# A change to a kernel

A Trainium2 kernel in raw Bass. Each change is traced through the code before it is run; then its result is given, and at the end why.

## The inputs

From the reference program:

~~~python
D_MODEL = 1024
BATCH = 1
SEQ = 1024
DEPTH = 1
DEC_BATCH = 8
DEC_SEQ = 1
PAST_LEN = 1024
PAGE_SIZE = 128
DA_HEADS = 4
DA_QK_DIM = 64
DA_V_DIM = 2 * DA_QK_DIM
FX_HEADS = 8
FX_DIM = 64
DA_Q_COLS = DA_HEADS * 2 * DA_QK_DIM
DA_K_COLS = DA_HEADS * 2 * DA_QK_DIM
DA_V_COLS = DA_HEADS * DA_V_DIM
FX_COLS = FX_HEADS * FX_DIM
D_IN = DA_Q_COLS + DA_K_COLS + DA_V_COLS + 3 * FX_COLS + FX_HEADS
MIX_WIDTH = DA_HEADS * DA_V_DIM + FX_HEADS * FX_DIM
D_FF = 2816
CONV_W = 3
ROPE_THETA = 10000.0
Q_BLOCK = 128
NORM_EPS = 1e-6
kernel_name = "hymba_diff_fox_convffn_step"
_drawn_inputs = setup_inputs
def setup_inputs(seed: int = 0) -> dict:
    key = jax.random.key(seed)
    ks = iter(jax.random.split(key, 40))
    f32 = jnp.float32
    nrm = lambda shape, s=1.0: jax.random.normal(next(ks), shape, f32) * s
    n_pages = PAST_LEN // PAGE_SIZE
    n_pool = (DEC_BATCH * n_pages * 5) // 4
    perm = jax.random.permutation(next(ks), n_pool)[:DEC_BATCH * n_pages]
    page_table = perm.reshape(DEC_BATCH, n_pages).astype(jnp.int32)
    return {
        "x_prompt": nrm((BATCH, SEQ, D_MODEL)),
        "x_sample": nrm((DEC_BATCH, DEC_SEQ, D_MODEL)),
        "cache_diff_k": nrm((DEPTH, n_pool, PAGE_SIZE, DA_HEADS, 2 * DA_QK_DIM)),
        "cache_diff_v": nrm((DEPTH, n_pool, PAGE_SIZE, DA_HEADS, DA_V_DIM)),
        "cache_fox_k": nrm((DEPTH, n_pool, PAGE_SIZE, FX_HEADS, FX_DIM)),
        "cache_fox_v": nrm((DEPTH, n_pool, PAGE_SIZE, FX_HEADS, FX_DIM)),
        "cache_fox_logf": jax.nn.log_sigmoid(3.0 + nrm((DEPTH, n_pool, PAGE_SIZE, FX_HEADS))),
        "state_ffn_conv": nrm((DEPTH, DEC_BATCH, CONV_W - 1, D_FF)),
        "page_table": page_table,
        "attn_pre_g": 1.0 + nrm((DEPTH, D_MODEL), 0.02),
        "w_in": nrm((DEPTH, D_MODEL, D_IN), D_MODEL ** -0.5),
        "b_f": 3.0 + nrm((DEPTH, FX_HEADS), 0.1),
        "lam_q1": nrm((DEPTH, DA_QK_DIM), 0.1),
        "lam_k1": nrm((DEPTH, DA_QK_DIM), 0.1),
        "lam_q2": nrm((DEPTH, DA_QK_DIM), 0.1),
        "lam_k2": nrm((DEPTH, DA_QK_DIM), 0.1),
        "subln_g": 1.0 + nrm((DEPTH, DA_V_DIM), 0.02),
        "w_o": nrm((DEPTH, MIX_WIDTH, D_MODEL), MIX_WIDTH ** -0.5),
        "attn_post_g": 1.0 + nrm((DEPTH, D_MODEL), 0.02),
        "ffn_pre_g": 1.0 + nrm((DEPTH, D_MODEL), 0.02),
        "w_gate": nrm((DEPTH, D_MODEL, D_FF), D_MODEL ** -0.5),
        "w_up": nrm((DEPTH, D_MODEL, D_FF), D_MODEL ** -0.5),
        "conv_w": nrm((DEPTH, CONV_W, D_FF), CONV_W ** -0.5),
        "conv_b": nrm((DEPTH, D_FF), 0.02),
        "w_down": nrm((DEPTH, D_FF, D_MODEL), D_FF ** -0.5),
        "ffn_post_g": 1.0 + nrm((DEPTH, D_MODEL), 0.02),
    }
def setup_inputs(seed=0):
    import zlib
    import numpy as np
    out = dict(_drawn_inputs(seed))
    spreads = {}
    factors = {'lam_q2': 8.0,
     'subln_g': 3.59,
     'attn_post_g': 3.51,
     'ffn_pre_g': 2.781,
     'conv_b': 5.025,
     'ffn_post_g': 16.997,
     'cache_fox_logf': 2.99}
    for name, (base, spread) in spreads.items():
        noise = np.random.default_rng([zlib.crc32(name.encode()), seed]).standard_normal(out[name].shape)
        drawn = base * np.exp(spread * noise) if base else spread * noise
        out[name] = __import__('jax').numpy.asarray(drawn.astype(out[name].dtype))
    for name, factor in factors.items():
        out[name] = (out[name] * factor).astype(out[name].dtype)
    return out
~~~

## The kernel

This version passes the check below. Parts that the changes do not touch are left out, as marked.

~~~python
import math
from contextlib import ExitStack
import numpy as np
import concourse.bass as bass
from concourse import mybir
F32 = mybir.dt.float32
F32R = mybir.dt.float32r
BF16 = mybir.dt.bfloat16
I32 = mybir.dt.int32
ALU = mybir.AluOpType
ACT = mybir.ActivationFunctionType
AX = mybir.AxisListType.X
P = 128
D = 1024
KC = D // P
SEQ = 1024
NT = SEQ // P
# ... lines 18 to 23 left out
MAPS = 8
HD = 64
# ... lines 26 to 31 left out
NEG = -1e37
THETA = 10000.0
LO_ROW = 32
# ... lines 35 to 38 left out
C_ID, C_MASK, C_SUFFIX, C_ONES, C_HM, C_SELB, C_SIGN, C_ROPE, C_SELH = (
# ... lines 40 to 61 left out
        at = C_ROPE + t * P
# ... lines 63 to 66 left out
        for row in (0, LO_ROW, HD, HD + LO_ROW):
# ... lines 68 to 72 left out
    def at(self, off, name, cols, dt=F32):
        assert off + (2 if dt == BF16 else 4) * cols <= 212800, (name, off + 4 * cols)
        key = (off, name, cols, dt)
        if key not in self.made:
            self.made[key] = self._make(off, name, cols, dt)
        return self.made[key]
# ... lines 79 to 81 left out
def view(tensor, **dims):
    names = list(dims)
    return tensor[:, :].rearrange("p (%s) -> p %s" % (" ".join(names), " ".join(names)),
                             **{n: dims[n] for n in names[:-1]})
# ... lines 86 to 97 left out
R_ROPE = R_ZS - 4 * (KC * P + (NT + 1) * P)
R_TMP = R_ROPE - 8 * GRP
def project(nc, io, place):
# ... lines 101 to 132 left out
    sem = lambda n: io["ctx"].enter_context(nc.semaphore("a_" + n))
    consts_in, ssq_done, ms_done, rstd_done = map(sem, ["consts_in", "ssq_done", "ms_done", "rstd_done"])
# ... lines 135 to 169 left out
    with nc.Block() as block:
        @block.sync
        def _(sp):
# ... lines 173 to 235 left out
        def _(pool):
# ... lines 237 to 257 left out
        def _(act):
# ... lines 259 to 298 left out
            for j, (i, t) in enumerate(steps):
# ... lines 300 to 309 left out
                else:
                    act.wait_ge(stored[slot], 16 * ((i * NT + t) // 2))
                    act.activation(zst[:, slot, :], bank, ACT.Copy).then_inc(evac, 1)
# ... lines 313 to 330 left out
                if (i, t) == (5, 1):
                    act.wait_ge(f_step, 3)
                    act.activation(f_sb[:, 72:144], f_sb[:, 72:144], ACT.Exp).then_inc(f_step, 1)
                    act.wait_ge(f_step, 4)
                    act.activation(f_sb[:, 144:216], f_sb[:, 72:144], ACT.Ln, bias=1.0).then_inc(f_step, 1)
# ... lines 336 to 344 left out
        def _(dve):
            dve.wait_ge(consts_in, 64)
            def lo_part(t):
                n = P if t < NT else DB
                for half in range(2):
# ... lines 350 to 352 left out
                    if t < NT:
                        hi, dst = ht_hi_f[:, sl, t * P:t * P + n], ht_lo[:, sl, t * P:t * P + n]
                    else:
                        hi, dst = hsp[:, sl, 0:n].bitcast(F32), hsp[:, sl, LO_ROW:LO_ROW + n]
                    if t == NT:
                        dve.tensor_tensor(ht_lo[:, sl, SEQ:], src, ht_hi_f[:, sl, SEQ:], ALU.subtract)
                    dve.tensor_tensor(dst, src, hi, ALU.subtract).then_inc(lo_done, 1)
            def norm(t):
# ... lines 361 to 364 left out
                dve.scalar_tensor_tensor(xn[0:n, t % 2, :], x_sb[t % XS][0:n, :], rstd[0:n, t:t + 1], g_bc[0:n, :],
                                         ALU.mult, ALU.mult).then_inc(xn_done, 1)
# ... lines 367 to 374 left out
            dve.tensor_tensor(wf_lo, wf_raw, wf_hi.bitcast(F32), ALU.subtract).then_inc(wf_done, 1)
            def w_split(q):
# ... lines 377 to 379 left out
                dve.tensor_tensor(w_lo[sl], raw[:, q % RAW, :, :], w_hi[sl].bitcast(F32), ALU.subtract).then_inc(w_lo_done, 1)
# ... lines 381 to 384 left out
            for j, (i, t) in enumerate(steps):
# ... lines 386 to 389 left out
                if uses_zraw(i, t):
# ... lines 391 to 394 left out
                    if t == NT:
                        ins = dve.tensor_tensor(zs[0:DB, blk, :], PS[0:DB, j % 4, :], src, ALU.add)
# ... lines 397 to 403 left out
                    if is_rope(i, t):
# ... lines 405 to 409 left out
                        dve.tensor_tensor(t1, src.rearrange("p (m c) -> p m c", c=HD), cos, ALU.mult).then_inc(rope_step, 1)
                        dve.tensor_tensor(t2[:, :, 0, :], xv[:, :, 1, :], sin[:, :, 0:HD // 2], ALU.mult).then_inc(rope_step, 1)
                        dve.tensor_tensor(t2[:, :, 1, :], xv[:, :, 0, :], sin[:, :, HD // 2:HD], ALU.mult).then_inc(rope_step, 1)
# ... lines 413 to 423 left out
                if (i, t) == (0, NT):
# ... lines 425 to 429 left out
                    dve.tensor_tensor(f_sb[:, 0:72].rearrange("p (t h) -> p t h", h=MAPS),
                                      f_sb[:, 144:216].rearrange("p (t h) -> p t h", h=MAPS),
                                      b_f.rearrange("p (a h) -> p a h", a=1).to_broadcast([P, NS, MAPS]),
                                      ALU.add).then_inc(f_step, 1)
                    dve.wait_ge(f_step, 2)
                    dve.scalar_tensor_tensor(f_sb[:, 72:144], f_sb[:, 0:72], -1.0, f_sb[:, 0:72], ALU.mult, ALU.min).then_inc(f_step, 1)
                if (i, t) == (5, 2):
                    dve.wait_ge(f_step, 5)
                    dve.scalar_tensor_tensor(f_sb[:, 0:72], f_sb[:, 0:72], 0.0, f_sb[:, 144:216], ALU.min, ALU.subtract).then_inc(f_step, 1)
                for g in pages_at.get(steps[j - 1] if j else None, []):
                    dve.wait_ge(mult_done, g + 1)
                    dve.tensor_reduce(scores[:, :].rearrange("p (k g m) -> p k g m", k=2, m=MAPS)[:, :, g, :], kpage[:, g % KP, :].rearrange("p (k m c) -> p k m c", k=2, c=HD),
                                      AX, ALU.add).then_inc(red_done, 1)
        @block.tensor
        def _(pe):
            pe.wait_ge(consts_in, 64)
# ... lines 446 to 487 left out
def value_pages(io, place):
# ... lines 489 to 494 left out
    def load(sp, g):
        page = sp.value_load(io["pt_sb"][0:1, g:g + 1], min_val=0, max_val=NPOOL - 1)
        for kind, cache in enumerate((io["c_dv"], io["c_fv"])):
            sp.dma_start(slot(g)[:, kind * GRP:(kind + 1) * GRP], cache[bass.ds(page * P, P), :]).then_inc(vp_in[g % VP][0], 16)
    return slot, vp_in, load
def decode_constants(io, place):
    consts = place.at(R_ROPE, "consts", C_ROPE - C_SUFFIX)
    lamv = view(place.at(R_TMP, "lam_vectors", 6 * HD), v=6, n=HD)
    if "d_consts_in" not in io:
        io["d_consts_in"] = io["ctx"].enter_context(io["nc"].semaphore("d_consts_in"))
    def load(sp):
        sp.dma_start(consts[:, :], io["consts"][:, C_SUFFIX:C_ROPE]).then_inc(io["d_consts_in"], 16)
        for n, name in enumerate(("lam_q1", "lam_k1", "lam_q2", "lam_k2")):
            sp.dma_start(lamv[:, n, :], io[name].to_broadcast([P, HD])).then_inc(io["d_consts_in"], 16)
    return consts, lamv, io["d_consts_in"], load
def attention_inputs(io, place):
    o = R_WO
    qk = view(place.at(o, "qk_rows", 2 * 2 * NT * P), s=2, a=2, t=NT, n=P); o += 16 * NT * P
    o += 16 * NT * P
    vr = view(place.at(o, "v_rows", 2 * NT * P), s=2, t=NT, n=P); o += 8 * NT * P
# ... lines 515 to 521 stand in the diff
    def load_constants(sp):
        src = io["consts"][:, C_ID:C_ID + 2 * P].rearrange("(h p) (a n) -> p a h n", h=2, a=2)
# ... lines 524 to 537 stand in the diff
    scores = place.at(R_SCORES, "scores", 2 * DB * PAGES * MAPS)
    sc5 = scores[:, :].rearrange("p (k b n m) -> p k b n m", k=2, b=DB, m=MAPS)
    sck = scores[:, :].rearrange("p (k c) -> p k c", k=2)
    f_sb = place.at(R_F, "f_tmp", 3 * (NT + 1) * MAPS)
    lf = view(place.at(R_LF, "lf_pages", DB * PAGES * MAPS), b=DB, n=PAGES * MAPS)
    small = place.at(R_SMALL, "small", 64)
    vpage, vp_in, load_value_page = value_pages(io, place)
    o = 4 * 4 * 2 * GRP
    epad = view(place.at(o, "e_pad", 2 * DB * PAGES * HD), k=2, g=DB * PAGES, c=HD); o += 8 * DB * PAGES * HD
    consts, lamv, consts_in, _ = decode_constants(io, place)
    suffix, ones = consts[:, 0:P], consts[:, P:2 * P]
    hm = consts[:, C_HM - C_SUFFIX:C_HM - C_SUFFIX + GRP]
    selb = consts[:, C_SELB - C_SUFFIX:C_SELB - C_SUFFIX + DB]
    sgn = consts[:, C_SIGN - C_SUFFIX:C_SIGN - C_SUFFIX + 2]
# ... lines 552 to 566 left out
    sem = lambda n: io["ctx"].enter_context(nc.semaphore("d_" + n))
    zeroed, v_step, fb_done, mt_done, nm_done, e_done, lc_done = map(
        sem, ["zeroed", "v_step", "fb_done", "mt_done", "nm_done", "e_done", "lc_done"])
    pads_ready, padded, sel_done, lam_step = map(sem, ["pads_ready", "padded", "sel_done", "lam_step"])
    v_used = sem("v_used")
    diag8 = ident[0:DB, 0:DB].rearrange("p (k b m) -> p k b m", k=1, m=1).to_broadcast([DB, 2, DB, MAPS])
    with nc.Block() as block:
        @block.sync
        def _(sp):
# ... lines 576 to 579 left out
            load_constants, load_unit = attention_inputs(io, place)[-2:]
# ... lines 581 to 587 left out
        def _(pool):
            pool.memset(epad[:, :, :, :], 0.0).then_inc(zeroed, 1)
        @block.scalar
        def _(act):
            act.wait_ge(lam_step, 3)
            act.activation(lsum, lsum, ACT.Exp).then_inc(lam_step, 1)
            act.wait_ge(v_step, io["D_SUB"])
            act.activation(scores[:, :], scores[:, :], ACT.Exp).then_inc(e_done, 1)
            act.wait_ge(v_step, io["D_PN"])
            act.activation(npad[0:DB, :], npad[0:DB, :], ACT.Exp).then_inc(e_done, 1)
            act.wait_ge(zeroed, 1)
            act.wait_ge(e_done, 2)
            for b in range(DB):
                act.activation(epad[:, 1, b * PAGES:(b + 1) * PAGES, b * MAPS:(b + 1) * MAPS], sc5[:, 1, b, :, :], ACT.Copy).then_inc(padded, 1)
        @block.vector
        def _(dve):
            count = [0]
            def step(ins):
                ins.then_inc(v_step, 1)
                count[0] += 1
                dve.wait_ge(v_step, count[0])
            dve.wait_ge(consts_in, 80)
# ... lines 610 to 622 left out
            for n in range(2):
                dve.tensor_tensor(lamv[:, 4 + n, :], lamv[:, 2 * n, :], lamv[:, 2 * n + 1, :], ALU.mult).then_inc(lam_step, 1)
            dve.wait_ge(lam_step, 2)
            dve.tensor_reduce(lsum, lamv[:, 4:6, :], AX, ALU.add).then_inc(lam_step, 1)
# ... lines 627 to 669 left out
        def _(pe):
            pe.wait_ge(consts_in, 80)
# ... lines 672 to 677 left out
            pe.matmul(FB.rearrange("p (b n m) -> p b n m", b=DB, m=MAPS), ones[0:DB, :],
                      lfpad[0:DB, :].rearrange("p (b n m) -> p b n m", b=DB, n=1).to_broadcast([DB, DB, PAGES, MAPS]),
                      start=False, stop=True, skip_group_check=True).then_inc(fb_done, 1)
            pe.wait_ge(v_step, io["D_M1"])
            pe.transpose(MT[:, 0:P], m1[:, :], ident[:, :]).then_inc(mt_done, 1)
            pe.matmul(MC[:, 0:1], npad[0:DB, :], ones[0:DB, 0:1], start=True, stop=True).then_inc(mt_done, 1)
            pe.wait_ge(v_step, io["D_DIAG"])
            pe.matmul(NM[:, 0:P], ones, diag[:, :], start=True, stop=True).then_inc(nm_done, 1)
            pe.wait_ge(v_step, io["D_L"])
            pe.matmul(LC[:, 0:1], m1[:, :], ones[:, 0:1], start=True, stop=False)
            pe.matmul(LC[:, 0:1], npad[0:DB, :], ones[0:DB, 0:1], start=False, stop=True).then_inc(lc_done, 1)
            pe.wait_ge(padded, 2 * DB)
            for k, g in enumerate((VA, VF)):
                pe.matmul(DOUT[k * HD:(k + 1) * HD, :], npad[0:DB, k * HD:(k + 1) * HD], zs[0:DB, g, :], start=True, stop=False,
                          skip_group_check=True)
            for g in range(DB * PAGES):
                loaded, before = vp_in[g % VP]
                pe.wait_ge(loaded, before + 32 * (g // VP + 1))
                for k in range(2):
                    ins = pe.matmul(DOUT[k * HD:(k + 1) * HD, :], epad[:, k, g, :], vpage(g)[:, k * GRP:(k + 1) * GRP],
                                    start=False, stop=(g == DB * PAGES - 1), skip_group_check=True)
                ins.then_inc(v_used, 1)
            pe.wait_ge(v_step, io["D_GATED"])
            for k, dst in ((0, OD), (1, OF)):
                ins = pe.matmul(dst[0:DB, :], selb[k * HD:(k + 1) * HD, :], gated[k * HD:(k + 1) * HD, :], start=True, stop=True)
# ... lines 703 to 706 left out
def attend(nc, io, place):
# ... lines 708 to 712 left out
    kt = view(place.at(o, "k_t", 2 * SEQ), s=2, n=SEQ); o += 8 * SEQ
    qt = view(place.at(o, "q_t", 2 * SEQ), s=2, n=SEQ); o += 8 * SEQ
    at = view(place.at(o, "a_t", 3 * 2 * SEQ), s=3, m=2, k=NT, q=P); o += 24 * SEQ
    asum = view(place.at(o, "a_sum", 2 * SEQ), s=2, n=SEQ); o += 8 * SEQ
    ot = view(place.at(o, "o_transposed", 2 * P), s=2, q=P); o += 8 * P
    assert o <= R_ID
# ... lines 719 to 730 stand in the diff
    lft, csum, ones = probs[0:MAPS, 0, :], probs[0:MAPS, 1, :], probs[0:MAPS, 5, :]
# ... lines 732 to 737 stand in the diff
        sem, ["max_done", "exp_done", "l_step", "a_ready", "pv_done", "pv_copy", "back_done", "o_done"])
    UNITS = 8
    NJ = UNITS * NT
    unit = lambda J: J // NT
    tile = lambda J: J % NT
    fox = lambda J: J >= 4 * NT
    PREP = (("k", 0), ("k", 1), ("q", 0), ("q", 1))
    blocks_of = lambda t: [(c, min(4, t + 1 - c)) for c in range(0, t + 1, 4)]
    def prep_at(J):
        u, n = unit(J) + 1, tile(J) - 4
        return (u,) + PREP[n] if n >= 0 and u < UNITS else None
    turns = [(None, u, kind, half) for u, (kind, half) in ((0, p) for p in PREP)]
    for J in range(NJ + 2):
        if J < NJ and prep_at(J):
            turns.append((None,) + prep_at(J))
        if J >= 2:
            turns += [(J - 2, m, c, nblk) for m in range(1 + fox(J - 2)) for c, nblk in blocks_of(tile(J - 2))]
# ... lines 755 to 759 left out
    t_end = [1 + max(n for n, b in enumerate(turns) if b[0] == J) for J in range(NJ)]
    p_end = [1 + max(n for n, b in enumerate(turns) if b[0] is None and b[1] == u) for u in range(UNITS)]
    s_bank, s_free, at_bank, last_in = [], [], 0, [0] * 4
    for J in range(NJ):
        w = 2 * (tile(J) // 4 + 1)
        s_bank.append(at_bank)
        s_free.append(max(last_in[at_bank:at_bank + w]))
        last_in[at_bank:at_bank + w] = [J + 1] * w
        at_bank = (at_bank + w) % 4
    def s_psum(J, m):
        n = (tile(J) + 1) * P
        w = tile(J) // 4 + 1
        first = s_bank[J] + m * w
        return PS[:, first:first + w, :].rearrange("p b c -> p (b c)")[:, 0:n]
# ... lines 774 to 783 stand in the diff
                sp.dma_start(wo_raw[:, 4 * s:4 * s + 4, :], io["w_o"].rearrange("(k p) n -> p k n", p=P)[:, 4 * s:4 * s + 4, :]).then_inc(wo_in, 16)
# ... lines 785 to 791 stand in the diff
            eng.wait_ge(t_done, n + 1)
            if J is None:
                _, u, kind, half = turns[n]
                if u >= 2:
                    for m in range(2):
                        eng.wait_ge(qk_done[m], NT * (u - 1))
                copy((kt, qt)[kind == "q"][:, u % 2, half * 512:half * 512 + 512], PS[:, 4 + n % 2, :]).then_inc(done, 1)
            else:
                _, m, c, nblk = turns[n]
                if J >= 3:
                    eng.wait_ge(pv_done, J - 2)
                copy(at[:, J % 3, m, c:c + nblk, :], PS[:, 4 + n % 2, 0:nblk * P].rearrange("p (k q) -> p k q", q=P)).then_inc(done, 1)
# ... lines 804 to 812 stand in the diff
                    if on_act[b]:
                        kind = turns[b][2]
                        evacuate(act, lambda dst, src: act.activation(dst, src, ACT.Copy, scale=SCALE if kind == "q" else 1.0), act_evac, b)
                    b += 1
            turned(len(PREP))
            for J in range(NJ + 4):
# ... lines 819 to 830 stand in the diff
                    K = J - 3
                    act.wait_ge(pv_done, K + 1)
                    if K >= 4 * NT + 2:
                        act.wait_ge(back_done, K - 4 * NT - 1)
                    act.activation(ot[:, K % 2, :], PS[:, 6 + K % 2, 0:P], ACT.Copy).then_inc(pv_copy, 1)
        @block.vector
        def _(dve):
            b = 0
            steps = [0, 0]
            def step(n, s, ins):
                ins.then_inc(s, 1)
                steps[n] += 1
                dve.wait_ge(s, steps[n])
# ... lines 844 to 857 stand in the diff
                    if not on_act[b]:
# ... lines 859 to 869 stand in the diff
                dve.wait_ge(exp_done, 2 * J + 2)
                if fox(J):
                    dve.reciprocal(st[:, 4:6], st[:, 2:4]).then_inc(l_step, 1)
                    steps[1] += 1
                    return
                step(1, l_step, dve.reciprocal(st[:, 4:6], st[:, 2:4]))
                step(1, l_step, dve.scalar_tensor_tensor(st[:, 6:7], st[:, 2:3], neg_lam, st[:, 5:6], ALU.mult, ALU.mult))
                if J >= 2:
                    dve.wait_ge(t_done, t_end[J - 2])
                p0 = 2 * (J % 3)
                dve.scalar_tensor_tensor(asum[:, J % 2, 0:n], probs[:, p0 + 1, 0:n], st[:, 6:7], probs[:, p0, 0:n],
                                         ALU.mult, ALU.add).then_inc(a_ready, 1)
            def rows_out(J):
                u, t = unit(J), tile(J)
                src = PS[:, 6 + J % 2, P:2 * P]
                dst, l_r = o_all[:, t, u * P:(u + 1) * P], stat[:, J % 8, 4:6]
                if fox(J):
                    dve.wait_ge(back_done, J - 4 * NT + 1)
                    dve.wait_ge(l_step, l_count[J])
                    dve.tensor_tensor(dst.rearrange("p (m c) -> p m c", m=2), src.rearrange("p (m c) -> p m c", m=2),
                                      l_r.rearrange("p (m c) -> p m c", c=1).to_broadcast([P, 2, HD]), ALU.mult).then_inc(o_done, 1)
                else:
                    dve.wait_ge(pv_done, J + 1)
                    dve.tensor_scalar(dst, src, l_r[:, 0:1], None, ALU.mult).then_inc(o_done, 1)
            l_count = [2 * J + 2 if not fox(J) else 8 * NT + J - 4 * NT + 1 for J in range(NJ)]
            turned(len(PREP))
            for J in range(NJ + 4):
# ... lines 897 to 905 left out
                if 2 <= J < NJ + 2:
                    turned(t_end[J - 2])
        @block.tensor
        def _(pe):
            b = 0
# ... lines 911 to 917 stand in the diff
                        pe.wait_ge(act_evac, act_count[b - 1])
                    else:
                        pe.wait_ge(dve_evac, dve_count[b - 1])
                return PS[:, 4 + b % 2, :]
            def prep(u, kind, half):
                nonlocal b
                if (kind, half) == PREP[0]:
                    pe.wait_ge(load_in[u % 2], 16 * 3 * (u // 2 + 1))
                dst = bank()
                for c in range(4):
                    ins = pe.transpose(dst[:, c * P:(c + 1) * P], qk_rows[:, u % 2, (kind == "q") + 0, 4 * half + c, :], ident[:, :])
                ins.then_inc(t_done, 1)
                b += 1
            def scores(J):
                u, t = unit(J), tile(J)
                if t == 0:
# ... lines 934 to 961 stand in the diff
                if fox(J):
                    pe.wait_ge(exp_done, 2 * J + 2)
                else:
                    pe.wait_ge(a_ready, J + 1)
                for m in range(1 + fox(J)):
                    src = probs[:, 2 * (J % 3) + m, :] if fox(J) else asum[:, J % 2, :]
                    for c, nblk in blocks_of(t):
# ... lines 969 to 971 left out
                        ins.then_inc(t_done, 1)
                        b += 1
            def pv(J):
                u, t = unit(J), tile(J)
                pe.wait_ge(act_evac, act_count[t_end[J]])
                pe.wait_ge(dve_evac, dve_count[t_end[J]])
                if J >= 2:
                    pe.wait_ge(o_done, J - 1)
                if fox(J):
                    for k in range(t + 1):
                        for m in range(2):
                            c = slice(m * HD, (m + 1) * HD)
# ... lines 984 to 1015 left out
def ffn_weights(io, place):
# ... lines 1017 to 1027 left out
    def split_hi(act, q):
        act.wait_ge(raw_in[q % 2], 16 * (q // 2 + 1))
        act.activation(w_hi[:, q % WR, :, :], raw[:, q % 2, :, :], ACT.Copy).then_inc(gu_hi, 1)
    def split_lo(pool, q):
        pool.wait_ge(gu_hi, q + 1)
        pool.tensor_tensor(w_lo[:, q % WR, :, :], raw[:, q % 2, :, :], w_hi[:, q % WR, :, :].bitcast(F32), ALU.subtract).then_inc(gu_lo, 1)
    return w_hi, w_lo, gu_lo, load, split_hi, split_lo
def merge(nc, io, place):
# ... lines 1036 to 1053 left out
    sem = lambda n: io["ctx"].enter_context(nc.semaphore("c_" + n))
    sub_in, consts_in, consts_done, zeroed, w_hi_done, w_lo_done = map(sem, ["sub_in", "consts_in", "consts_done", "zeroed", "w_hi_done", "w_lo_done"])
    x_in = [sem("x_in0"), sem("x_in1")]
    x2_stored = [sem("x2_stored0"), sem("x2_stored1")]
    a_sq, a_rstd, a_norm, pool_step, t_done, t_hi, t_lo, b_done = map(
        sem, ["a_sq", "a_rstd", "a_norm", "pool_step", "t_done", "t_hi", "t_lo", "b_done"])
    y_sq, y_rstd, y_scaled, x2_done, x2_sq, x2_rstd, h_done = map(
        sem, ["y_sq", "y_rstd", "y_scaled", "x2_done", "x2_sq", "x2_rstd", "h_done"])
# ... lines 1062 to 1074 left out
    A, Y, X = 0, 16, 20
    with nc.Block() as block:
        @block.sync
        def _(sp):
            sp.dma_start(g_sub[:, :], io["subln_g"].to_broadcast([P, P])).then_inc(sub_in, 16)
            sp.dma_start(g_post[:, :], io["attn_post_g"].to_broadcast([P, D])).then_inc(consts_in, 16)
            sp.dma_start(g_pre[:, :], io["ffn_pre_g"].to_broadcast([P, D])).then_inc(consts_in, 16)
            for t in range(NS + 1):
                if t == NT:
                    sp.wait_ge(t_done, a_batch[NT - 1] + 2)
# ... lines 1085 to 1098 left out
        def _(pool):
            n_step = 0
            def rstd(t, cs, width, done):
                nonlocal n_step
                n = rows(t)
                pool.tensor_scalar(st[0:n, 1, cs], st[0:n, 0, cs], 1.0 / width, EPS, ALU.mult, ALU.add).then_inc(pool_step, 1)
# ... lines 1105 to 1124 left out
        def _(act):
            b = 0
            def hi(t):
                nonlocal b
                n = rows(t)
                for half in range(2):
                    act.wait_ge(t_done, b + 1)
                    src = PS[:, 4 + b % 4, 0:4 * n].rearrange("p (k n) -> p k n", n=n)
                    act.activation(ht_hi[:, 4 * half:4 * half + 4, t * P:t * P + n], src, ACT.Copy).then_inc(t_hi, 1)
                    b += 1
            def a_squares(v):
                n = rows(v)
                for k in range(4):
# ... lines 1138 to 1142 left out
                    act.activation(junk[0:n, 1, 0:P], attn(v)[:, k * P:(k + 1) * P], ACT.Square, accum_out=st[0:n, 0, c:c + 1]).then_inc(a_sq, 1)
            for v in range(2):
                a_squares(v)
            for k in range(KC):
                act.activation(w_hi[:, k, :], w_raw[:, k, :], ACT.Copy).then_inc(w_hi_done, 1)
# ... lines 1148 to 1150 left out
            for t in range(NS + 2):
                u = t - 1
                if 0 <= u < NS:
# ... lines 1154 to 1159 left out
                    act.activation(junk[0:n, 0, :], y_of(u), ACT.Square, accum_out=st[0:n, 0, Y + u % 2:Y + u % 2 + 1]).then_inc(y_sq, 1)
# ... lines 1161 to 1175 left out
        def _(dve):
            b = 0
            def lo(t):
# ... lines 1179 to 1231 left out
        def _(pe):
# ... lines 1233 to 1274 left out
def ffn(nc, io, place):
# ... lines 1276 to 1293 left out
    stat = view(place.at(o, "stat", 4 * 16), k=4, c=16); o += 256
# ... lines 1295 to 1297 left out
    bias = cst[:, :, 2 * DB + 3]
# ... lines 1299 to 1307 left out
    sem = lambda n: io["ctx"].enter_context(nc.semaphore("e_" + n))
# ... lines 1309 to 1319 left out
    t_done, y_sq, y_step, y_rstd, n_done, out_early, out_late = map(
        sem, ["t_done", "y_sq", "y_step", "y_rstd", "n_done", "out_early", "out_late"])
# ... lines 1322 to 1336 left out
    with nc.Block() as block:
        @block.sync
        def _(sp):
# ... lines 1340 to 1343 left out
            def load_unit(q):
# ... lines 1345 to 1376 left out
        def _(pool):
# ... lines 1378 to 1394 left out
            for t in range(NS):
# ... lines 1396 to 1399 left out
                pool.tensor_tensor(stat[0:n, 2, t:t + 1], stat[0:n, 1, t:t + 1], stat[0:n, 3, t:t + 1], ALU.pow).then_inc(y_rstd, 1)
                if 1 <= t <= EARLY:
# ... lines 1402 to 1404 left out
                    pool.tensor_tensor(out[:, u % OS, :], out[:, u % OS, :], xr[:, u % OS, :], ALU.add).then_inc(out_early, 1)
        @block.scalar
        def _(act):
# ... lines 1408 to 1412 left out
            for f in range(FC + 2):
                if 2 * f + 2 < 2 * FC:
                    hi_unit(2 * f + 2)
                if f < FC:
# ... lines 1417 to 1422 left out
                    for i in range(3):
                        act.activation(gb[:, f % 2, 2 + i * THIRD:2 + (i + 1) * THIRD], PS[:, GATE_BANKS[i], 0:THIRD], ACT.Copy).then_inc(g_evac, 1)
                if 2 * f + 3 < 2 * FC:
                    hi_unit(2 * f + 3)
                for q in down_halves(f):
# ... lines 1428 to 1432 left out
                    act.activation(wd_parts(q // 4)[0][:, q // 2 % 2, q % 2 * 512:q % 2 * 512 + 512], wd_raw[:, q % 2, :], ACT.Copy).then_inc(wdh, 1)
# ... lines 1434 to 1439 left out
                act.activation(cbuf[:, f % 2, :], gb[:, f % 2, 2:2 + TOK], ACT.Identity, bias=bias[:, f:f + 1], scale=taps[2][:, f:f + 1]).then_inc(c_init, 1)
# ... lines 1441 to 1445 left out
                act.activation(a_hi[:, f % 4, :], cbuf[:, f % 2, :], ACT.Copy).then_inc(a_hi_done, 1)
            for n in range(6):
                w = min(4, FC - 4 * n) * P
                act.wait_ge(tt_done, n + 1)
                act.activation(tail_rows[0:DB + 2, 4 * n * P:4 * n * P + w], PS[0:DB + 2, 4 + n % 2, 0:w], ACT.Copy).then_inc(tt_copy, 1)
            for t in range(NS):
                n = rows(t)
                act.wait_ge(t_done, t + 1)
                if t:
                    act.wait_ge(y_sq, t)
                act.activation(sq[0:n, :], y_of(t), ACT.Square, accum_out=stat[0:n, 0, t:t + 1]).then_inc(y_sq, 1)
        @block.vector
        def _(dve):
            def norm(t):
# ... lines 1460 to 1463 left out
                dve.scalar_tensor_tensor(out[0:n, t % OS, :], y_of(t), stat[0:n, 2, t:t + 1], g_post[0:n, :], ALU.mult, ALU.mult).then_inc(n_done, 1)
                if t >= EARLY:
                    dve.wait_ge(n_done, t + 1)
                    dve.wait_ge(x2_in[t % OS], 16 * (t // OS + 1))
                    dve.tensor_tensor(out[0:n, t % OS, :], out[0:n, t % OS, :], xr[0:n, t % OS, :], ALU.add).then_inc(out_late, 1)
            def sums(g):
                for n in range(PER):
# ... lines 1471 to 1482 left out
                    else:
                        dve.tensor_tensor(dst, src, dst, ALU.add).then_inc(acc_done, 1)
# ... lines 1485 to 1487 left out
            for f in range(FC):
                c, g = cbuf[:, f % 2, :], gb[:, f % 2, :]
                dve.wait_ge(c_init, f + 1)
                for j, back in ((1, 1), (0, 2)):
                    s = conv_step if j else conv_done
                    dve.scalar_tensor_tensor(c[:, 0:SEQ], g[:, 2 - back:2 - back + SEQ], taps[j][:, f:f + 1], c[:, 0:SEQ],
                                             ALU.mult, ALU.add).then_inc(s, 1)
                    dve.scalar_tensor_tensor(c[:, SEQ:], state[:, f, :, j], taps[j][:, f:f + 1], c[:, SEQ:],
                                             ALU.mult, ALU.add).then_inc(s, 1)
# ... lines 1497 to 1500 left out
                for i in range(3):
                    cols = slice(i * THIRD, (i + 1) * THIRD)
                    dve.tensor_tensor(c[:, cols], PS[:, UP_BANKS[i], 0:THIRD], c[:, cols], ALU.mult).then_inc(mul_done, 1)
# ... lines 1504 to 1509 left out
        def _(pe):
            def unit(q):
                f, up = divmod(q, 2)
                s = q % WR
                pe.wait_ge(gu_lo, q + 1)
                for i in range(3):
                    if f:
                        pe.wait_ge((g_evac, mul_done)[up], 3 * (f - 1) + i + 1)
                    if q == 0 and i < 2:
                        continue
                    ins = ffn_product(pe, PS, (GATE_BANKS, UP_BANKS)[up][i], w_hi, w_lo, ht_hi, ht_lo, s, i)
                ins.then_inc((gate_done, up_done)[up], 1)
            def turn(t):
# ... lines 1523 to 1534 left out
                ins.then_inc(t_done, 1)
# ... lines 1536 to 1577 left out
_SHAPES = {
# ... lines 1579 to 1582 left out
    "lam_q1": (1, HD), "lam_k1": (1, HD), "lam_q2": (1, HD), "lam_k2": (1, HD), "subln_g": (1, P),
# ... lines 1584 to 1586 left out
_OUTS = [("y", (1, SEQ, D)), ("ys", (DB, 1, D)), ("o_dk", (1, 1, SEQ, 4, P)), ("o_dv", (1, 1, SEQ, 4, P)),
         ("o_fk", (1, 1, SEQ, 8, HD)), ("o_fv", (1, 1, SEQ, 8, HD)), ("o_flf", (1, 1, SEQ, 8)),
         ("o_conv", (1, 1, 2, FF)), ("o_sdk", (1, DB, 1, 4, P)), ("o_sdv", (1, DB, 1, 4, P)),
         ("o_sfk", (1, DB, 1, 8, HD)), ("o_sfv", (1, DB, 1, 8, HD)), ("o_sflf", (1, DB, 1, 8)),
         ("o_sconv", (1, DB, 2, FF))]
_FLAT = {"y": (SEQ, D), "ys": (DB, D), "o_dk": (SEQ, GRP), "o_dv": (SEQ, GRP), "o_fk": (SEQ, GRP),
         "o_fv": (SEQ, GRP), "o_flf": (SEQ, MAPS), "o_conv": (2, FF), "o_sdk": (DB, GRP), "o_sdv": (DB, GRP),
         "o_sfk": (DB, GRP), "o_sfv": (DB, GRP), "o_sflf": (DB, MAPS), "o_sconv": (DB, 2, FF)}
_ALIAS = {"x": "x_prompt", "xs": "x_sample", "c_dk": "cache_diff_k", "c_dv": "cache_diff_v",
          "c_fk": "cache_fox_k", "c_fv": "cache_fox_v", "c_lf": "cache_fox_logf"}
def build(nc, io):
    with ExitStack() as ctx:
        io["ctx"], io["nc"] = ctx, nc
        place = Place(nc, 16544)
        io["PS"] = ctx.enter_context(nc.psum_tensor("PS", [P, 8, 512], F32))
# ... lines 1602 to 1607 stand in the diff
            phase(nc, io, place)
PHASES = [project, decode, attend, merge, ffn]
def kernel(**inputs):
    import concourse.bacc as _bacc
    from concourse.bass_utils import run_bass_kernel_spmd as _run
    nc = _bacc.Bacc("TRN2", target_bir_lowering=False, num_devices=1)
    arrays, io = {}, {}
    for name, shape in _SHAPES.items():
        a = np.ascontiguousarray(inputs[name]).reshape(shape)
        arrays[f"in_{name}"] = a
        io[name] = nc.dram_tensor(f"in_{name}", a.shape, mybir.dt.from_np(a.dtype), kind="ExternalInput").ap()
    consts = shape_constants()
    arrays["in_consts"] = consts
    io["consts"] = nc.dram_tensor("in_consts", consts.shape, F32, kind="ExternalInput").ap()
    for short, name in _ALIAS.items():
        io[short] = io[name]
    for name, _ in _OUTS:
        io[name] = nc.dram_tensor(f"out_{name}", _FLAT[name], F32, kind="ExternalOutput").ap()
# ... lines 1626 to 1628 left out
~~~

## The check

Each version is built for the chip and then run in the instruction-level simulator with its race detector on. The run must end, and the outputs must be finite and agree with the reference within bounds. A version can fail by a data race, a semaphore race, a deadlock, NaN or inf, wrong values, a read of memory that it has not written, or a refusal by the build. The simulator fills memory that was never written with NaN and refuses most reads of bytes that still belong to an earlier tile.

## Change 1, to the kernel above

~~~diff
--- before.py
+++ after.py
@@ -515,7 +515,6 @@
     probs = view(place.at(o, "probs", 6 * SEQ), s=6, n=SEQ); o += 24 * SEQ
     assert o <= R_ZS
     craw = probs[:, 2, 0:4 * P].rearrange("p (a h n) -> p a h n", a=2, h=2)
-    selraw = probs[:, 3, :]
     if "b_load_in" not in io:
         io["b_load_in"] = [io["ctx"].enter_context(io["nc"].semaphore(f"b_{n}")) for n in ("load_in0", "load_in1", "consts_in")]
     *load_in, consts_in = io["b_load_in"]
@@ -524,14 +523,13 @@
         for m in range(2):
             for h in range(2):
                 sp.dma_start(craw[m * HD:(m + 1) * HD, :, h, :], src[:, :, h, :]).then_inc(consts_in, 16)
-        sp.dma_start(selraw, io["consts"][:, C_SELH:C_SELH + MAPS * P]).then_inc(consts_in, 16)
     def load_unit(sp, u, parts=(0, 1, 2)):
         q, c, kc = io["q_dram"], u * P, u % 4 * P
         k, v = (io["o_dk"], io["o_dv"]) if u < 4 else (io["o_fk"], io["o_fv"])
         k_q_v = ((qk[:, u % 2, 0, :, :], k, kc), (qk[:, u % 2, 1, :, :], q, c), (vr[:, u % 2, :, :], v, kc))
         for dst, src, at in [k_q_v[n] for n in parts]:
             sp.dma_start(dst, src[:, at:at + P].rearrange("(t p) c -> p t c", p=P)).then_inc(load_in[u % 2], 16)
-    return qk, vr, probs, craw, selraw, load_in, consts_in, load_constants, load_unit
+    return qk, vr, probs, craw, load_in, consts_in, load_constants, load_unit
 def decode(nc, io, place):
     ident = place.at(R_ID, "ident", P)
     zs = view(place.at(R_ZS, "z_sample", 6 * GRP), g=6, n=GRP)
@@ -719,12 +717,12 @@
     o = R_FREE
     o_all = view(place.at(o, "o_all", NT * D), t=NT, n=D); o += 4 * NT * D
     assert o == R_WO
-    qk_rows, vr, probs, craw, selraw, load_in, consts_in, _, load_unit = attention_inputs(io, place)
+    qk_rows, vr, probs, craw, load_in, consts_in, _, load_unit = attention_inputs(io, place)
     o += 40 * NT * P + 24 * SEQ
     wo_raw = output_weights(place)[0]
     o = R_ZS + 4 * 6 * GRP
-    cb = place.at(o, "gate_sums", SEQ, F32R); o += 4 * SEQ
-    selh = view(place.at(o, "sel_head", MAPS * P, F32R), h=MAPS, n=P); o += 4 * MAPS * P
+    zmask = place.at(o, "zeros_mask", SEQ); o += 4 * SEQ
+    gate = view(place.at(o, "gate", 4 * SEQ), u=2, m=2, n=SEQ); o += 16 * SEQ
     cid = view(place.at(o, "ident_bf", 4 * P, BF16), a=2, h=2, n=P); o += 8 * P
     stat = view(place.at(o, "stat", 8 * 8), s=8, c=8); o += 256
     assert o <= 212800
@@ -732,6 +730,8 @@
     PS = io["PS"]
     sem = lambda n: io["ctx"].enter_context(nc.semaphore("b_" + n))
     consts_done, ones_done, lft_done, cb_step = map(sem, ["consts_done", "ones_done", "lft_done", "cb_step"])
+    mask_in, gate_stored = map(sem, ["mask_in", "gate_stored"])
+    gate_in = [sem("gate_in0"), sem("gate_in1")]
     t_done, act_evac, dve_evac, wo_in = map(sem, ["t_done", "act_evac", "dve_evac", "wo_in"])
     qk_done = [sem("qk_done0"), sem("qk_done1")]
     max_done, exp_done, l_step, a_ready, pv_done, pv_copy, back_done, o_done = map(
@@ -774,10 +774,23 @@
     with nc.Block() as block:
         @block.sync
         def _(sp):
+            def load_gates(u):
+                for m in range(2):
+                    h = 2 * (u - 4) + m
+                    sp.dma_start(gate[:, u % 2, m, :], io["gate_dram"][h:h + 1, :].to_broadcast([P, SEQ])).then_inc(gate_in[u % 2], 16)
+            sp.dma_start(zmask[:, SEQ - P:], io["consts"][:, C_MASK:C_MASK + P]).then_inc(mask_in, 16)
+            sp.wait_ge(cb_step, 2)
+            sp.dma_start(io["gate_dram"], csum).then_inc(gate_stored, 16)
+            sp.wait_ge(gate_stored, 16)
             for u in range(2, UNITS):
                 sp.wait_ge(t_done, p_end[u - 2])
                 sp.wait_ge(pv_done, NT * (u - 1))
                 load_unit(sp, u)
+                if u < 4:
+                    load_gates(u + 2)
+                elif u < 6:
+                    sp.wait_ge(max_done, 2 * NT * (u + 1))
+                    load_gates(u + 2)
             for s in (1, 0):
                 if s == 0:
                     sp.wait_ge(t_done, p_end[UNITS - 1])
@@ -785,7 +798,7 @@
             sp.wait_ge(wo_in, 32)
         @block.gpsimd
         def _(pool):
-            pool.memset(cb[:, :].bitcast(F32), 0.0).then_inc(ones_done, 1)
+            pool.memset(zmask[:, 0:SEQ - P], 0.0).then_inc(ones_done, 1)
             pool.memset(ones, 1.0).then_inc(ones_done, 1)
         def evacuate(eng, copy, done, n):
             J = turns[n][0]
@@ -804,9 +817,8 @@
         @block.scalar
         def _(act):
             b = 0
-            act.wait_ge(consts_in, 80)
+            act.wait_ge(consts_in, 64)
             act.activation(cid[:, :, :, :], craw, ACT.Copy).then_inc(consts_done, 1)
-            act.activation(selh[:, :, :], selraw.rearrange("p (h n) -> p h n", n=P), ACT.Copy).then_inc(consts_done, 1)
             def turned(to):
                 nonlocal b
                 while b < to:
@@ -819,12 +831,9 @@
                 if J < NJ:
                     for m in range(2):
                         act.wait_ge(max_done, 2 * J + m + 1)
-                        if J >= 3 and not fox(J - 3):
-                            act.wait_ge(a_ready, J - 2)
-                        elif J >= 3:
-                            act.wait_ge(t_done, t_end[J - 3])
-                        act.activation(probs[:, 2 * (J % 3) + m, 0:(tile(J) + 1) * P], s_psum(J, m),
-                                       ACT.Exp, bias=stat[:, J % 8, m:m + 1], accum_out=stat[:, J % 8, 2 + m:3 + m]).then_inc(exp_done, 1)
+                        p = probs[:, 2 * (J % 3) + m, 0:(tile(J) + 1) * P]
+                        act.activation(p, p, ACT.Exp, bias=stat[:, J % 8, m:m + 1], scale=-1.0,
+                                       accum_out=stat[:, J % 8, 2 + m:3 + m]).then_inc(exp_done, 1)
                 if 2 <= J < NJ + 2:
                     turned(t_end[J - 2])
                 if 3 <= J < NJ + 3 and fox(J - 3):
@@ -844,14 +853,7 @@
             dve.wait_ge(lft_done, 1)
             step(0, cb_step, dve.tensor_copy(lft, PS[0:MAPS, 0:2, :].rearrange("p b c -> p (b c)")))
             dve.wait_ge(ones_done, 2)
-            step(0, cb_step, dve.tensor_tensor_scan(csum, ones, lft, 0.0, ALU.mult, ALU.add))
-            step(0, cb_step, dve.tensor_scalar(csum, csum, -1.0, None, ALU.mult))
-            for m in range(2):
-                hi = cb[m * HD:m * HD + MAPS, :]
-                step(0, cb_step, dve.tensor_copy(hi, csum))
-            for m in range(2):
-                lo = cb[m * HD + LO_ROW:m * HD + LO_ROW + MAPS, :]
-                step(0, cb_step, dve.tensor_tensor(lo, csum, cb[0:MAPS, :].bitcast(F32), ALU.subtract))
+            step(0, cb_step, dve.tensor_tensor_scan(csum, ones, lft, 0.0, ALU.mult, ALU.subtract))
             def turned(to):
                 nonlocal b
                 while b < to:
@@ -859,11 +861,21 @@
                         evacuate(dve, dve.tensor_copy, dve_evac, b)
                     b += 1
             def maxima(J):
+                u, n = unit(J), (tile(J) + 1) * P
+                if J == 0:
+                    dve.wait_ge(mask_in, 16)
+                if fox(J) and tile(J) == 0:
+                    dve.wait_ge(gate_in[u % 2], 32 * (u // 2 - 1))
                 for m in range(2):
                     dve.wait_ge(qk_done[m], J + 1)
-                    if J >= 4:
-                        dve.wait_ge(exp_done, 2 * (J - 3))
-                    dve.tensor_reduce(stat[:, J % 8, m:m + 1], s_psum(J, m), AX, ALU.max, negate=True).then_inc(max_done, 1)
+                    if J >= 3:
+                        if fox(J - 3):
+                            dve.wait_ge(t_done, t_end[J - 3])
+                        else:
+                            dve.wait_ge(a_ready, J - 2)
+                    bias = gate[:, u % 2, m, 0:n] if fox(J) else zmask[:, SEQ - n:]
+                    dve.tensor_tensor_reduce(probs[:, 2 * (J % 3) + m, 0:n], s_psum(J, m), bias, -1.0, -NEG * 10, ALU.add, ALU.min,
+                                             stat[:, J % 8, m:m + 1]).then_inc(max_done, 1)
             def weights(J):
                 st = stat[:, J % 8, :]
                 n = (tile(J) + 1) * P
@@ -911,7 +923,7 @@
             for t in range(NT):
                 ins = pe.transpose(PS[0:MAPS, t // 4, t % 4 * P:t % 4 * P + P], f_sb[:, t * MAPS:(t + 1) * MAPS], ident[:, :])
             ins.then_inc(lft_done, 1)
-            pe.wait_ge(consts_done, 2)
+            pe.wait_ge(consts_done, 1)
             def bank():
                 if b >= 2:
                     if on_act[b - 2]:
@@ -934,28 +946,26 @@
                     pe.wait_ge(act_evac, act_count[p_end[u]])
                     pe.wait_ge(dve_evac, dve_count[p_end[u]])
                 if s_free[J]:
-                    pe.wait_ge(exp_done, 2 * s_free[J])
+                    pe.wait_ge(max_done, 2 * s_free[J])
                 elif J == 0:
-                    pe.wait_ge(cb_step, 7)
+                    pe.wait_ge(cb_step, 1)
                 halves = range(t // 4 + 1)
                 width = lambda h: min(512, (t + 1) * P - h * 512)
                 last = width(halves[-1])
                 half_rows = [slice(0, HD), slice(HD, P)]
                 for h in halves:
                     for m, r in enumerate(half_rows):
-                        pe.matmul(s_psum(J, m)[:, h * 512:h * 512 + width(h)], qt[r, u % 2, t * P:(t + 1) * P],
-                                  kt[r, u % 2, h * 512:h * 512 + width(h)], start=True, stop=False, skip_group_check=True)
+                        ins = pe.matmul(s_psum(J, m)[:, h * 512:h * 512 + width(h)], qt[r, u % 2, t * P:(t + 1) * P],
+                                        kt[r, u % 2, h * 512:h * 512 + width(h)], start=True, stop=not fox(J), skip_group_check=True)
+                        if h == halves[-1] and not fox(J):
+                            ins.then_inc(qk_done[m], 1)
                 if fox(J):
-                    for h in halves:
+                    for h in range(2):
                         for m, r in enumerate(half_rows):
-                            pe.matmul(s_psum(J, m)[:, h * 512:h * 512 + width(h)], selh[r, 2 * (u - 4) + m, :],
-                                      cb[r, h * 512:h * 512 + width(h)], start=False, stop=False, skip_group_check=True)
-                for h in range(2):
-                    for m, r in enumerate(half_rows):
-                        ins = pe.matmul(s_psum(J, m)[:, t * P:(t + 1) * P], cid[r, 0, h, :], cid[r, 1, h, :],
-                                        start=False, stop=h == 1, skip_group_check=True)
-                        if h:
-                            ins.then_inc(qk_done[m], 1)
+                            ins = pe.matmul(s_psum(J, m)[:, t * P:(t + 1) * P], cid[r, 0, h, :], cid[r, 1, h, :],
+                                            start=False, stop=h == 1, skip_group_check=True)
+                            if h:
+                                ins.then_inc(qk_done[m], 1)
             def turn(J):
                 nonlocal b
                 t = tile(J)
@@ -1602,6 +1612,7 @@
         io["pt_sb"] = nc.alloc_sbuf_tensor_at("pt_sb", [1, DB * PAGES], I32, offset=place.base + R_PT)
         io["q_dram"] = nc.dram_tensor("q_dram", (SEQ, 2 * GRP), F32).ap()
         io["qs_dram"] = nc.dram_tensor("qs_dram", (DB, 2 * GRP), F32).ap()
+        io["gate_dram"] = nc.dram_tensor("gate_dram", (MAPS, SEQ), F32).ap()
         io["x2_dram"] = nc.dram_tensor("x2_dram", (TOK, D), F32).ap()
         io.update(D_PADS=6, D_M1=12, D_DIAG=15, D_SUB=18, D_PN=20, D_L=24, D_GATED=28)
         for phase in PHASES:
~~~

### Trace

**Step 1. Hunks in order.**
- `attention_inputs`: drops `selraw` (probs slot 3), its DMA and one return item. `consts_in` now gets four increments of 16, which is 64.
- `attend` setup: `cb` and `selh` go. `zmask` (4096 B) and `gate` (16384 B, two unit slots by two maps) come in. New semaphores are `mask_in`, `gate_stored` and `gate_in[2]`.
- sync: adds a mask DMA into `zmask`, a store of `csum` to `gate_dram`, and broadcast loads of gate rows.
- gpsimd: clears `zmask[:, 0:896]`.
- scalar: waits for 64 and makes only `cid`. Exp now runs in place on `probs`, with scale -1.
- vector: the scan subtracts, the negation and the hi/lo rows go, and `maxima` writes `probs` with `tensor_tensor_reduce`.
- tensor: waits `consts_done` 1, `cb_step` 1 and `max_done`. The gate matmuls go, and the mask matmul is kept for fox only.
- `build`: adds `gate_dram` (8, 1024).

**Step 2. Constants.** Two m times two h DMAs give 4 × 16 = 64, matching `act.wait_ge(consts_in, 64)`. One activation increments `consts_done` once, matching `pe.wait_ge(consts_done, 1)`. The return tuple loses one name and so does its unpacking, and `[-2:]` in decode still yields the two load functions. These counts agree.

**Step 3. Space.** The old pair took 4096 + 4096 B and the new pair takes 4096 + 16384 B, so growth is 12288 B. The end is R_ZS + 12288 + 4096 + 16384 + 1024 + 256 = R_ZS + 34048, against 212800. R_ZS stands in left-out lines, as do R_F and R_SMALL, so neither the total nor an overlap can be formed.

**Step 4. Value of the gate.** The scan is `ones` times state, minus `lft`, from 0.0, so `csum` holds minus the running sum. The old code reached the same with an add scan and a multiply by -1.0. `cb_step` becomes 1 after the copy out of PSUM and 2 after the scan. The `sp.wait_ge(cb_step, 2)` before the store therefore sees a finished scan. PE's `cb_step` 1 at J = 0 covers the PSUM read of banks 0 and 1, the only thing `scores(0)` needs now that it reads no `cb`.

**Step 5. How long must `csum` stay intact?** Its bytes are `probs[0:MAPS, 1, :]`: slot 1, partitions 0 to 7, all 1024 columns. The new reader is `sp.dma_start(io["gate_dram"], csum).then_inc(gate_stored, 16)`, asynchronous once issued.

The next writer of slot 1 is `maxima(0)` at m = 1. Its destination is `probs[:, 2 * (J % 3) + m, 0:n]` = `probs[:, 1, 0:128]`, all partitions. Partitions 0 to 7, columns 0 to 127 are shared with the DMA's source.

Waits in front of that DVE write include:
- `mask_in` 16, from a DMA issued before the store and not implying it. The Trainium skill's page on DMA says completion is not FIFO per issuing engine, and that only the full semaphore count shows that the data has landed.
- `qk_done[0]` and `qk_done[1]` ≥ 1, from PE's `scores(0)`. PE there waits on `consts_done`, the prep evacuations, `load_in[0]` at 48 and `cb_step` 1.
- `ones_done` 2 and `lft_done`, both earlier.
- The J ≥ 3 clause does not apply.

Does any of these descend from `gate_stored`? Its only wait is `sp.wait_ge(gate_stored, 16)` on sync. After it, sync loads units from u = 2 on. Unit 0 raises `load_in[0]` by three DMAs of 16, and `load_unit` in the sync loop starts at 2, so unit 0 does not come from after that wait. The first unit loads belong to decode. Left-out lines 897 to 905 of the DVE loop are unchanged text, and `gate_stored` is a name that the diff creates, so they cannot wait on it.

The DMA read and the DVE write at J = 0 are therefore unordered. In the old code `csum` was read only by DVE, and the next writer was the Exp on ScalarE, behind `max_done`. The new reader on another queue received no matching wait.

**Step 6. Could timing hide it?** DVE first handles its share of the four prep turns and PE runs `scores(0)`, while the store has a fixed cost of about 2 µs. The values may come out right in a run. No semaphore makes that so, and two orders remain possible.

**Step 7. Gate loads.** Units 4 and 5 load at loop trips u = 2 and 3, into slots 0 and 1, with two increments of 16 each. `maxima` for u = 4 waits 32 × (2 − 1) = 32, and for u = 6 waits 64. Trip u = 4 waits `max_done` 2 × 8 × 5 = 80, every maximum through unit 4, before slot 0 is rewritten for unit 6. Trip 5 waits 96 for slot 1. All DRAM reads come after `gate_stored` 16. Slot reuse here is sound.

**Step 8. Mask and arithmetic.** For J = 0, `zmask[:, 896:]` is the mask tile. For tile 7, `zmask[:, 0:]` has 896 zeros, then the mask. The memset is covered by `ones_done` 2, and the DMA half by `mask_in`. The output is −(s + bias), its minimum is −max, and Exp of −1 × output + (−max) gives exp(s + bias − max). The reduction reads one PSUM input and one SBUF input, inside the skill's limit of one PSUM tensor for VectorE. Fox keeps the mask matmuls with `stop` on h = 1, and diff increments `qk_done` once per m on the last half.

**Step 9. Reuse of probs and banks.** At J = 3, `maxima` waits `a_ready` 1, so the Exp outputs and weights of J = 0 are consumed. At a middle fox trip J = 40, J − 3 = 37 is fox and the wait is `t_done` at `t_end[37]`, PE's transposes of those slots. At J = 63 it is `t_end[60]`. PE issues those transposes in trip 62, before `scores(63)` is needed, so no cycle shows. PSUM score banks now free at `max_done`, since Exp no longer reads them. Exp follows `max_done` on the same bytes.

**Step 10. Weighing.** The store of `csum` against `maxima(0)`, m = 1, is a missing order at the very start of attend. It holds on every schedule as an absence of a semaphore path. Unseen space or overlap is a lesser risk that cannot be ranked from printed lines. The forecast is a data race on `probs` slot 1, partitions 0 to 7.

Verdict before the run: it fails with a data race (chance of passing: 6 in 100).

### Result

The version failed with a data race.

~~~text
RaceCondition: Single-core race (core 0)
WRITE(probs_55_5076) without proper synchronization with prior op READ(probs_55_5076) that updates b_gate_stored to 16, but this WRITE only waited on b_gate_stored >= 0. The prior op is SDMA packets on HWDGE queue of SP (qSPDynamicHW) engines 0,1,2,3,4,5,6,7 (#321 on engine 0).
Prior Instruction I-5446 :  SP DMACopy wait:S[b_cb_step]>=2 out=[dt.float32@gate_dram_set:[[1024, 8], [1, 1024]]] in=[dt.float32@probs_55_5076_set+1024:[[6144, 8], [1, 1024]]] queue=qSPDynamicHW mode=Copy oob_is_err=True cce_op=AluOpType.bypass single_packet=False ant_dge_precooked=True  update:S[b_gate_stored]+=16
Current Instruction I-6207 : DVE TENSOR_TENSOR_REDUCE_ADD_MIN wait:S[b_qk_done1]>=1 out=[dt.float32@probs_55_5076_set+1024:[[6144, 128], [1, 128]], dt.float32@stat_68_5440_set+1:[[64, 128], [1, 1]]] in=[dt.float32@PS_set+512:[[4096, 128], [1, 128]], dt.float32@zeros_mask_65_5437_set+896:[[1024, 128], [1, 128]], 100000000000000000000000000000000000000, -1] isa_opcode=174 verify=True op_name=TENSOR_TENSOR_REDUCE_ADD_MIN rd1_en=True subdim=0 shape=CustomDveShape.TTSS imm2=0.0 row=1 perf_max=0 stateful=False 
~~~

## Trying a fix

Step 5 found it: I-5446 reads `csum` (b_gate_stored to 16), and I-6207, `maxima(0)` at m = 1, overwrites it. DVE must wait for `gate_stored` 16. Step 7 missed a cycle: sync's `max_done` 80 at u = 4 precedes `load_unit(5)`, which `prep(5)` needs at J = 36.

~~~diff
--- before.py
+++ after.py
@@ -789,7 +789,7 @@
                 if u < 4:
                     load_gates(u + 2)
-                elif u < 6:
-                    sp.wait_ge(max_done, 2 * NT * (u + 1))
-                    load_gates(u + 2)
+                elif u >= 6:
+                    sp.wait_ge(max_done, 2 * NT * (u - 1))
+                    load_gates(u)
             for s in (1, 0):
                 if s == 0:
@@ -865,4 +865,5 @@
                 if J == 0:
                     dve.wait_ge(mask_in, 16)
+                    dve.wait_ge(gate_stored, 16)
                 if fox(J) and tile(J) == 0:
                     dve.wait_ge(gate_in[u % 2], 32 * (u // 2 - 1))
~~~

The store needs only `cb_step` 2, already raised, so DVE's wait cannot block it. Maxima 37 to 39 stand behind `prep(5)`, so 80 was unreachable. At trips 6 and 7 the waits for 80 and 96 cover maxima of units 4 and 5, whose loads are already issued; `gate_in` still reaches 64. The remaining risk is an overlap of the 12288 added bytes with something placed in left-out lines, or the operand order of the new reduction. Chance of passing: 80 in 100.

The patched version passed the check.

The pass confirms that both edits together run without race or deadlock. It does not show that the second was needed: the deadlock was only traced, and neither edit ran alone. The patched version was not run on a chip. The patch cures the race, but its wait also holds back m = 0, which writes slot 0; it could stand before m = 1.

## Why change 1 failed

The rule is in the message: a compute engine's write over a DMA's source must be ordered after the DMA's reads. The Trainium skill's DMA page adds that the DMA engines finish independently, so only the full semaphore count shows that all of them are done.

Before the change `csum` had only DVE readers, and `pe.wait_ge(cb_step, 7)` put them ahead of every score, so also ahead of the Exp that writes slot 1.

A chip is exposed too: if the write overtook the read, `gate_dram` would hold score data. How often it would is not run.

The trace in hindsight. The forecast was right; step 5 decided it.

Step 7, "Slot reuse here is sound", and step 9, "no cycle shows", passed over a deadlock (traced in the try, not run). One link to add: `maxima(39)` waits `t_end[36]`, which lies after unit 5's first prep turn in `turns`, and that prep waits `load_in[1]` at 144. The PE's trip loop stands in left-out lines, so this takes `turns` as the order in which it issues its turns. Step 9's "no cycle shows" is false; step 7's slot order itself holds.

Step 5's unit 0 loads in decode rest on left-out lines. The result settles part of step 3's doubt: the version was built and reached attend's instructions, so `assert o <= 212800` held. The patched version keeps that layout and passed, so no overlap spoiled the checked outputs.

To carry over. When a scratch row gains a DMA reader, find the next writer of those bytes, here the engine that took over the `probs` write, and require that the engine's write be ordered after that DMA's reads, for example by its own wait for the DMA's full semaphore count or through a chain of waits that holds it. When a wait is put into an in-order load queue, check that its condition does not need a load queued behind it.
